# A change to a kernel

A Trainium2 kernel in raw Bass. Each change is traced through the code before it is run; then its result is given, and at the end why.

## The inputs

From the reference program:

~~~python
D_MODEL = 1024
BATCH = 1
SEQ = 1024
DEPTH = 1
CHUNK = 128
A_WIDTH = D_MODEL
A_GROUPS = 8
A_GROUP_DIM = A_WIDTH // A_GROUPS
N_HEADS = 16
HEAD_DIM = 64
B_WIDTH = N_HEADS * HEAD_DIM
DILATED_PATTERNS = ((128, 1), (512, 4), (2048, 16))
BLOCK = 128
N_BRANCHES = 2
EPS = 1e-6
NEG_INF = -1e30
IN_COLS = 3 * A_WIDTH + 4 * B_WIDTH + N_BRANCHES * D_MODEL
DEPTH_2 = 2
N_A = DEPTH_2 // 2
N_B = DEPTH_2 - N_A
EXPAND = 2
D_INNER = EXPAND * D_MODEL
SSM_HEAD_DIM = 64
SSM_HEADS = D_INNER // SSM_HEAD_DIM
N_GROUPS = 4
HEADS_PER_GROUP = SSM_HEADS // N_GROUPS
D_STATE = 128
CONV_K = 4
CONV_DIM = D_INNER + 2 * N_GROUPS * D_STATE
IN_PROJ_DIM = 2 * D_INNER + 2 * N_GROUPS * D_STATE + SSM_HEADS
DT_MIN = 0.001
DT_MAX = 0.1
SB_HEAD_DIM = 64
SB_HEADS = D_MODEL // SB_HEAD_DIM
SB_WIDTH = SB_HEADS * SB_HEAD_DIM
SB_BLOCK = 128
PLE_DIM = 256
NORM_EPS = 1e-6
_drawn_inputs = setup_inputs
def setup_inputs(seed=0):
    out = dict(first_inputs(seed))
    for name, value in second_inputs(seed + 1).items():
        if name != "x":
            out[name + "_2"] = value
    return out
def setup_inputs(seed=0):
    import zlib
    import numpy as np
    out = dict(_drawn_inputs(seed))
    spreads = {}
    factors = {'g_v': 6.271,
     'm_conv_b_2': 5.911,
     'kv_norm_2': 4.08,
     'k_norm_2': 8.0,
     's_norm_2': 4.242,
     'q_norm_2': 8.0,
     'ple_norm_2': 5.928}
    for name, (base, spread) in spreads.items():
        noise = np.random.default_rng([zlib.crc32(name.encode()), seed]).standard_normal(out[name].shape)
        drawn = base * np.exp(spread * noise) if base else spread * noise
        out[name] = __import__('jax').numpy.asarray(drawn.astype(out[name].dtype))
    for name, factor in factors.items():
        out[name] = (out[name] * factor).astype(out[name].dtype)
    return out
~~~

## The kernel

This version passes the check below. Parts that the changes do not touch are left out, as marked.

~~~python
from contextlib import ExitStack
import numpy as np
import concourse.bass as bass
from concourse import mybir
F32 = mybir.dt.float32
F32R = mybir.dt.float32r
ALU = mybir.AluOpType
ACT = mybir.ActivationFunctionType
P = 128
S = 1024
DM = 1024
KT = DM // P
# ... lines 13 to 15 left out
HEADS = 16
HD = 64
PAIRS = HEADS // 2
NEG = -1e30
GROUPS = 4
GT = 4
# ... lines 22 to 26 left out
FIRST, N_TILES = {}, 0
for _name, _n in STAGES.items():
    FIRST[_name] = N_TILES
# ... lines 30 to 32 left out
VEC, N_VEC = {}, 0
# ... lines 34 to 38 left out
class Kernel:
    def __init__(self, nc, ctx, io):
        self.nc, self.io = nc, io
        self.taken = []
        def sb(name, shape, dt=F32):
            return ctx.enter_context(nc.sbuf_tensor(name, shape, dt))
# ... lines 45 to 51 left out
        self.acc = sb("acc", [P, S])
# ... lines 53 to 57 left out
        self.w_hi = ctx.enter_context(nc.semaphore("w_hi"))
        self.w_lo = ctx.enter_context(nc.semaphore("w_lo"))
    def semaphores(self, prefix):
        def sem(name):
            self.taken.append(self.nc.alloc_semaphore(prefix + name))
            return self.taken[-1]
# ... lines 64 to 70 left out
    def load_weight(self, sp, n, s):
        sp.dma_start(self.wraw[:, s, :, :], self.io["w"][n, :, :, :]).then_inc(self.w_land[s], 16)
    def load_ahead(self, sp, stage, skip_last=False):
        n0, count = FIRST[stage], STAGES[stage]
        pairs = count // 2 - (1 if skip_last else 0)
        with sp.Fori(0, pairs) as i:
            for s in range(2):
                sp.wait_ge(self.w_lo, 2 * i + (n0 + s + 1))
                self.load_weight(sp, 2 * i + (n0 + s + 2), s)
    def split_hi(self, act, lap, s):
        act.wait_ge(self.w_land[s], 16 * lap + 16)
        act.activation(self.whi[:, s, :, :], self.wraw[:, s, :, :], ACT.Copy).then_inc(self.w_hi, 1)
    def split_lo(self, dve, lap, s):
        dve.wait_ge(self.w_hi, 2 * lap + (s + 1))
        dve.tensor_tensor(self.wlo[:, s, :, :], self.wraw[:, s, :, :],
                          self.whi[:, s, :, :].bitcast(F32), ALU.subtract).then_inc(self.w_lo, 1)
# ... lines 87 to 91 left out
    def dense(self, pe, out, s, xhi, xlo, x_ready=None):
        for k in range(KT):
            if x_ready is not None:
                pe.wait_ge(x_ready, k + 1)
            for half in range(2):
                last = self.products(pe, out[:, half * H:half * H + H], s, k, k, xhi, xlo, half,
                                     k == 0, k == KT - 1)
        return last
# ... lines 100 to 161 left out
def stage_v(K, x_sb, xhi, xlo, vN):
    nc, n0 = K.nc, FIRST["v"]
    with ExitStack() as ctx:
        sem = K.semaphores("v_")
        D = ctx.enter_context(nc.psum_tensor("v_D", [P, 2, S], F32))
        turned = ctx.enter_context(nc.psum_tensor("v_turned", [P, S], F32))
        sums = ctx.enter_context(nc.psum_tensor("v_sums", [P, H], F32))
        scaled = ctx.enter_context(nc.sbuf_tensor("v_scaled", [P, 2, S], F32))
# ... lines 170 to 172 left out
        mm, evac, gelu, vsq, vacc = sem("mm"), sem("evac"), sem("gelu"), sem("vsq"), sem("vacc")
# ... lines 174 to 287 left out
def stage_ug(K, D, xhi, xlo, vN, yhi, ylo):
    nc, io, n0 = K.nc, K.io, FIRST["ug"]
    with ExitStack() as ctx:
        sem = K.semaphores("ug_")
# ... lines 292 to 296 left out
        u, gate = K.sq[:, 0, :], K.sq[:, 1, :]
        y = K.acc[:, :]
        mm, u_scaled, g_scaled, u_gelu, g_silu = sem("mm"), sem("us"), sem("gs"), sem("gelu"), sem("silu")
        ws_land, bs_land, select_go = sem("ws_land"), sem("bs_land"), sem("select_go")
        wm_done, v_scaled, mix, biased, uy, y_done = sem("wm"), sem("vs"), sem("mix"), sem("biased"), sem("uy"), sem("y")
        y_hi, y_lo = sem("y_hi"), sem("y_lo")
        with nc.Block() as block:
# ... lines 304 to 339 left out
            def _(act):
                def group(g):
# ... lines 342 to 350 left out
                    act.activation(yhi[:, g, :], y, ACT.Copy).then_inc(y_hi, 1)
# ... lines 352 to 354 left out
            def _(dve):
# ... lines 356 to 360 left out
                def group(g, last=False):
                    gv = K.vec[:, bass.ds(g + VEC["g_v"], 1)]
                    dve.wait_ge(mm, 2 * g + 1)
# ... lines 364 to 369 left out
                    dve.scalar_tensor_tensor(m, m, gv, b, ALU.mult, ALU.add).then_inc(biased, 1)
# ... lines 371 to 375 left out
                    dve.wait_ge(mm, 2 * g + 2)
                    dve.tensor_tensor(gate, D[:, 1, :], K.R[:, :], ALU.mult).then_inc(g_scaled, 1)
                    K.split_lo(dve, g + (n0 // 2 + 1), 1)
                    dve.wait_ge(g_silu, g + 1)
                    dve.tensor_tensor(y, u, gate, ALU.mult).then_inc(y_done, 1)
                    dve.wait_ge(y_hi, g + 1)
                    dve.tensor_tensor(ylo[:, g, :], y, yhi[:, g, :].bitcast(F32), ALU.subtract).then_inc(y_lo, 1)
# ... lines 383 to 388 left out
def stage_pa(K, D, xhi, xlo, yhi, ylo, spill):
    nc, n0 = K.nc, FIRST["pa"]
    with ExitStack() as ctx:
        sem = K.semaphores("pa_")
        gate, merged = K.sq[:, 0, :], K.sq[:, 1, :]
        mm, g_scaled, g_sig, m_done, spilled = sem("mm"), sem("gs"), sem("sig"), sem("merged"), sem("spilled")
        with nc.Block() as block:
# ... lines 396 to 399 left out
            def _(pool):
                with pool.Fori(0, KT) as j:
                    pool.wait_ge(m_done, j + 2)
                    pool.dma_start(spill[j, :, :], merged).then_inc(spilled, 16)
                pool.wait_ge(spilled, 16 * KT)
            @block.tensor
            def _(pe):
                def gate_tile(j):
                    pe.wait_ge(K.w_lo, 2 * j + (n0 + 1))
                    pe.wait_ge(g_scaled, j + 1)
                    K.dense(pe, D[:, 0, :], 0, xhi, xlo).then_inc(mm, 1)
                def proj_tile(j):
                    pe.wait_ge(K.w_lo, 2 * j + (n0 + 2))
                    pe.wait_ge(m_done, j + 1)
                    K.dense(pe, D[:, 1, :], 1, yhi, ylo).then_inc(mm, 1)
                pe.sem_inc(mm, 1)
# ... lines 416 to 420 left out
            def _(act):
                def tile(j):
                    act.wait_ge(g_scaled, j + 2)
                    act.activation(gate, gate, ACT.Sigmoid).then_inc(g_sig, 1)
                    for s in range(2):
                        act.wait_ge(mm, 2 * j + s + 1)
                        K.split_hi(act, j + (n0 // 2 + 1), s)
                with act.Fori(0, KT) as j:
                    tile(j)
            @block.vector
            def _(dve):
                def tile(j):
                    dve.wait_ge(mm, 2 * j + 1)
                    dve.wait_ge(m_done, j + 1)
                    dve.tensor_tensor(gate, D[:, 0, :], K.R[:, :], ALU.mult).then_inc(g_scaled, 1)
                    K.split_lo(dve, j + (n0 // 2 + 1), 0)
                    dve.wait_ge(mm, 2 * j + 2)
                    dve.wait_ge(g_sig, j + 1)
                    if not (isinstance(j, int) and j == 0):
                        dve.wait_ge(spilled, 16 * j)
                    dve.tensor_tensor(merged, D[:, 1, :], gate, ALU.mult).then_inc(m_done, 1)
                    K.split_lo(dve, j + (n0 // 2 + 1), 1)
                for q in (g_scaled, m_done):
                    dve.sem_inc(q, 1)
                tile(0)
                with dve.Fori(1, KT) as j:
                    tile(j)
UNITS = [4, 4, 4, 3, 2, 4, 4, 3, 3, 3, 3, 2, 2, 4, 4, 3, 4, 4, 4]
N_UNITS = 4 * 2 * KT
SLOT_OF = [slot for slot, n in enumerate(UNITS) for _ in range(n)]
# ... lines 451 to 457 left out
def turns_of(slot):
    return [(u, g) for u in range(8) for g in range(U_GROUPS[u])
# ... lines 460 to 466 stand in the diff
    TK, TQ, TV, TG = range(4)
    with ExitStack() as ctx:
        sem = K.semaphores(name + "_")
        sb = lambda n, shape: ctx.enter_context(nc.sbuf_tensor(f"{name}_{n}", shape, F32))
# ... lines 471 to 475 left out
        gT, y_sb = sb("gT", [P, 2, S]), sb("y", [P, S])
        qT, kT = K.sq[:, 0, :], K.sq[:, 1, :]
# ... lines 478 to 484 left out
        vT = K.acc
# ... lines 486 to 490 left out
        dn, evac = sem("dn"), sem("evac")
        v_turn, v_hi, v_lo = sem("v_turn"), sem("v_hi"), sem("v_lo")
        qk, biased, ex = sem("qk"), sem("biased"), sem("ex")
        turn, t_hi, t_lo, pv, ri, even = sem("turn"), sem("t_hi"), sem("t_lo"), sem("pv"), sem("ri"), sem("even")
        reduce_go = sem("reduce_go")
# ... lines 496 to 502 stand in the diff
            def _(sp):
                for h in range(2):
                    sp.dma_start(bias[:, h, :], io["alibi"][h, :, :]).then_inc(b_land[h], 16)
                def pair(p):
                    for c in range(4):
# ... lines 508 to 526 stand in the diff
                    pool.wait_ge(k_hi, P_ + 1)
                    pool.sem_inc(dma_go, 1)
                    for h in range(2):
                        pool.dma_start(stack[HD - HD * h:P - HD * h, q, 2 + h, :],
                                       stack[HD * h:HD * h + HD, q, 2 + h, :]).then_inc(stacked, 16)
                def low_k(p, q):
                    pool.wait_ge(k_hi, p + 1)
                    if p > 0:
                        pool.wait_ge(even, 16 * p)
                    for h in range(2):
                        rows_h = slice(HD * h, HD * h + HD)
                        pool.tensor_tensor(k_low[rows_h, h, :], kT[rows_h, :],
                                           stack[rows_h, q, 2 + h, :].bitcast(F32), ALU.subtract).then_inc(k_lo, 1)
                        pool.wait_ge(k_lo, 2 * p + (h + 1))
                def output(p, q):
                    pool.wait_ge(y_add, 8 * p + 9)
                    pool.wait_ge(silu, p + 1)
# ... lines 544 to 556 stand in the diff
                    pool.dma_start(out[p, :, :], y_sb[:, :]).then_inc(y_left, 16)
                    pool.wait_ge(y_left, 16 * p + 16)
                    pool.sem_inc(y_free, 1)
# ... lines 560 to 562 left out
                split(0, 2)
                stack_parts(0, 0)
                low_k(0, 0)
# ... lines 566 to 575 stand in the diff
            @block.tensor
            def _(pe):
                def units(p, a, b):
                    for u in range(a, b):
                        c, half, k = u // (2 * KT), (u // KT) % 2, u % KT
                        if half == 0 and k == 0:
                            pe.wait_ge(K.w_lo, 4 * p + (n0 + c + 1))
                        if k == 0:
                            pe.wait_ge(evac, 8 * p + (2 * c + half + 1))
                        last = K.products(pe, D[:, half * H:half * H + H], c % 2, k, k, xhi, xlo, half,
                                          k == 0, k == KT - 1)
                        if k == KT - 1:
                            last.then_inc(dn, 1)
                def turn_v(p, g):
                    pe.wait_ge(evac, 8 * p + (2 * TV + g + 3))
                    if not (isinstance(p, int) and p == 0 and g == 0):
                        pe.wait_ge(v_lo, 2 * p + g)
                    for c in range(4):
                        col = (4 * g + c) * P
                        last = pe.transpose(pV[:, c * P:c * P + P], vT[:, col:col + P], K.ident[:, :])
                    last.then_inc(v_turn, 1)
                def score(p, q, r):
# ... lines 598 to 603 left out
                    for c0 in range(0, (i + 1) * P, H):
                        c1 = min(c0 + H, (i + 1) * P)
                        pe.matmul(scores[:, c0:c1], stack[:, q, h, i * P:i * P + P], stack[:, q, 2 + h, c0:c1],
                                  start=True, stop=False)
                        last = pe.matmul(scores[:, c0:c1], stack[:, q, h, i * P:i * P + P],
# ... lines 609 to 637 left out
                    last.then_inc(pv, 1)
                def pair(p, q, more):
                    u = 0
# ... lines 641 to 649 stand in the diff
                            turn_weights(p, unit, g)
                        if more and slot in (17, 18):
                            turn_v(p + 1, slot - 17)
                pe.sem_inc(pv, 2)
                pe.sem_inc(turn, 4)
                for c in range(4):
                    units(0, 16 * c, 16 * c + 16)
                for g in range(2):
                    turn_v(0, g)
# ... lines 659 to 664 stand in the diff
                    if not (isinstance(p, int) and p == 0 and c < 2):
                        act.wait_ge(dn, 8 * p + (2 * c - 2))
                    K.split_hi(act, 2 * p + (n0 // 2 + c // 2), c % 2)
# ... lines 668 to 674 left out
                def gate(p, q):
                    act.wait_ge(evac, 8 * p + 10)
                    act.activation(gT[:, q, :], gT[:, q, :], ACT.Silu).then_inc(silu, 1)
                def high(p, q, c):
                    act.wait_ge(evac, 8 * p + (2 * c + 4))
                    src, at, done = (qT, 0, q_hi) if c == TQ else (kT, 2, k_hi)
                    for h in range(2):
                        rows_h = slice(HD * h, HD * h + HD)
                        last = act.activation(stack[rows_h, q, at + h, :], src[rows_h, :], ACT.Copy)
                    last.then_inc(done, 1)
                def weights(p, r):
# ... lines 686 to 689 left out
                    act.activation(row, row, ACT.Exp, scale=-1.0,
# ... lines 691 to 703 left out
                def pair(p, q, more):
                    for slot in range(19):
# ... lines 706 to 709 left out
                        if slot < 16:
                            weights(p, slot)
                        if slot == 1:
# ... lines 713 to 727 stand in the diff
                    if more:
                        high_v(p + 1, 1 - q, 1)
                    part_y(p, 7)
# ... lines 731 to 733 left out
                high(0, 0, TQ)
# ... lines 735 to 737 left out
                for p in range(PAIRS):
                    pair(p, p % 2, p < PAIRS - 1)
            @block.vector
            def _(dve):
                def scale(p, q, c, half):
                    cols = slice(half * H, half * H + H)
                    dve.wait_ge(dn, 8 * p + (2 * c + half + 1))
                    if c == TK and not (p == 0):
                        dve.wait_ge(k_lo, 2 * p)
# ... lines 747 to 753 stand in the diff
                        dve.tensor_tensor(dst, D[:, cols], K.R[:, cols], ALU.mult).then_inc(evac, 1)
                def low_q(p, q, h):
                    dve.wait_ge(q_hi, p + 1)
                    rows_h = slice(HD * h, HD * h + HD)
                    dve.tensor_tensor(stack[HD - HD * h:P - HD * h, q, h, :], qT[rows_h, :],
                                      stack[rows_h, q, h, :].bitcast(F32), ALU.subtract).then_inc(q_lo, 1)
                def add_bias(p, r):
# ... lines 761 to 768 left out
                    dve.tensor_tensor_reduce(rows[:, ROW_AT[r]:ROW_AT[r] + n], scores[:, 0:n], bias[:, h, S - n:S],
                                             -1.0, 3e38, ALU.add, ALU.min, stat[:, r:r + 1]).then_inc(biased, 1)
# ... lines 771 to 790 left out
                def add_y(p, u):
# ... lines 792 to 796 left out
                    dve.tensor_tensor(y_sb[rows_h, 2 * P * j:2 * P * j + 2 * P], pO[rows_h, 0:2 * P],
                                      part[rows_h, :], ALU.add).then_inc(y_add, 1)
                def pair(p, q, more):
                    for slot in range(19):
                        if 1 <= slot <= 16:
                            normalise(p, slot - 1)
                        if slot in range(5, 19, 2):
                            add_y(p, slot // 2 - 2)
                        for unit, g in turns_of(slot - 1):
# ... lines 806 to 823 stand in the diff
                dve.sem_inc(biased, 1)
                dve.sem_inc(t_lo, 2)
                dve.sem_inc(y_add, 1)
                for c in range(4):
                    for half in range(2):
                        scale(0, 0, c, half)
                    if c == TQ:
                        for h in range(2):
                            low_q(0, 0, h)
                for g in range(2):
# ... lines 834 to 907 stand in the diff
        sem = K.semaphores(name + "_")
        D = ctx.enter_context(nc.psum_tensor(name + "_D", [P, 2, S], F32))
        x_hi, x_lo, mm, added, landed = sem("x_hi"), sem("x_lo"), sem("mm"), sem("added"), sem("landed")
        sq_done, acc_done = sem("sq"), sem("acc")
        src_land = [sem(f"src_land{k}") for k in range(KT // 2)]
        with nc.Block() as block:
            @block.sync
            def _(sp):
# ... lines 916 to 919 left out
                K.load_ahead(sp, name)
# ... lines 921 to 924 left out
            def _(pe):
                def tiles(i, first=False):
                    for s in range(2):
                        n = 2 * i + s
                        pe.wait_ge(K.w_lo, n + (n0 + 1))
                        if not first:
                            pe.wait_ge(added, n - 1)
                        K.dense(pe, D[:, s, :], s, xhi, xlo, x_lo if first and s == 0 else None).then_inc(mm, 1)
                tiles(0, first=True)
                with pe.Fori(1, KT // 2) as i:
                    tiles(i)
            @block.scalar
            def _(act):
# ... lines 938 to 941 left out
                def tiles(i, first=False):
                    for s in range(2):
                        n = 2 * i + s
                        act.wait_ge(mm, n + 1)
                        K.split_hi(act, i + (n0 // 2 + 1), s)
                        K.square_tile(act, K.sq[:, s, :], f_sb[:, n, :], n, added, n + 1, acc_done,
                                      first).then_inc(sq_done, 1)
# ... lines 949 to 952 left out
            def _(dve):
                def tiles(i):
                    for s in range(2):
                        n = 2 * i + s
                        dve.wait_ge(mm, n + 1)
                        dve.tensor_tensor(f_sb[:, n, :], D[:, s, :], f_sb[:, n, :], ALU.add).then_inc(added, 1)
# ... lines 959 to 973 left out
def stage_dt(K, x_sb, f_sb, xhi, xlo, dt, dte, acum, e_acum, e_end, acum_dram):
    nc, io = K.nc, K.io
    with ExitStack() as ctx:
        sem = K.semaphores("dt_")
        sb = lambda n, shape, dt=F32: ctx.enter_context(nc.sbuf_tensor("dt_" + n, shape, dt))
        D = ctx.enter_context(nc.psum_tensor("dt_D", [P, S], F32))
# ... lines 980 to 990 left out
        f_done, x_hi, x_lo, sq_done, acc_done = sem("f"), sem("x_hi"), sem("x_lo"), sem("sq"), sem("acc")
# ... lines 992 to 994 left out
        landed, h_done, l_done, mm = sem("landed"), sem("hi"), sem("lo"), sem("mm")
# ... lines 996 to 1108 left out
def stage_ssm(K, xhi, xlo, f_sb, dt, dte, acum, e_acum, e_end, acum_dram):
    nc, io, n0 = K.nc, K.io, FIRST["ssm"]
    with ExitStack() as ctx:
        sem = K.semaphores("ssm_")
        sb = lambda n, shape, dt=F32: ctx.enter_context(nc.sbuf_tensor("ssm_" + n, shape, dt))
        D = ctx.enter_context(nc.psum_tensor("ssm_D", [P, S], F32))
# ... lines 1115 to 1127 left out
        yhi = sb("yhi", [P, GT, S], F32R)
# ... lines 1129 to 1131 left out
        ylo = sb("ylo", [P, GT, S], F32R)
# ... lines 1133 to 1139 left out
        dn, evac = sem("dn"), sem("evac")
# ... lines 1141 to 1146 left out
        silu, yz, y_hi, y_lo = sem("silu"), sem("yz"), sem("y_hi"), sem("y_lo")
# ... lines 1148 to 1153 left out
        with nc.Block() as block:
# ... lines 1155 to 1179 left out
            def _(pe):
                def units(g, c, a, b):
                    for q in range(a, b):
                        half, k = q // KT, q % KT
                        if q == 0:
                            pe.wait_ge(K.w_lo, GROUP_TILES * g + (n0 + c + 1))
                        if k == 0:
                            pe.wait_ge(evac, OUTS * g + (2 * c + half + 1))
                        last = K.products(pe, D[:, half * H:half * H + H], c % 2, k, k, xhi, xlo, half,
                                          k == 0, k == KT - 1)
                        if k == KT - 1:
                            last.then_inc(dn, 1)
# ... lines 1192 to 1274 left out
            def _(act):
                def split(g, m, outs):
                    act.wait_ge(dn, OUTS * g + outs)
                    K.split_hi(act, 7 * g + (n0 // 2 + m // 2), m % 2)
                def conv_tile(c, g):
                    return (BC[:, c, :], 16 + 4 * c + g) if c < 2 else (xs[:, c - 2, :], 4 * g + (c - 2))
                def group(g):
                    for c in range(6):
                        dst, t = conv_tile(c, g)
                        act.wait_ge(evac, OUTS * g + (2 * c + 4))
                        act.activation(dst, u[:, c % 2, :], ACT.Identity,
                                       scale=K.vec[:, bass.ds(4 * t + (VEC["conv_w"] + 3), 1)],
# ... lines 1287 to 1312 left out
                    def high_y(k, cols):
                        act.sem_inc(high_go, 1)
                        return act.activation(yhi[:, k, cols], xs[:, k, cols], ACT.Copy,
                                              scale=K.vec[:, bass.ds(4 * g + (VEC["y_norm"] + k), 1)])
# ... lines 1317 to 1342 left out
            def _(dve):
                def split(g, m):
                    K.split_lo(dve, 7 * g + (n0 // 2 + m // 2), m % 2)
                def scale(g, o, dst, half):
                    cols = slice(half * H, half * H + H)
                    dve.wait_ge(dn, OUTS * g + (o + 1))
                    dve.tensor_tensor(dst[:, cols], D[:, cols], K.R[:, cols], ALU.mult).then_inc(evac, 1)
# ... lines 1350 to 1490 left out
def stage_stick(K, xhi, xlo, f_sb, f_dram, stack, out):
    nc, io = K.nc, K.io
    name = "stick"
    n0 = FIRST[name]
    TK, TV, TQ, TG = range(4)
    with ExitStack() as ctx:
        sem = K.semaphores(name + "_")
        sb = lambda n, shape: ctx.enter_context(nc.sbuf_tensor(f"{name}_{n}", shape, F32))
        ps = lambda n, cols: ctx.enter_context(nc.psum_tensor(f"{name}_{n}", [P, cols], F32))
        D = ps("D", S)
# ... lines 1501 to 1504 left out
        gT, y_sb = sb("gT", [P, 2, S]), sb("y", [P, S])
        qT = sb("qT", [P, S])
# ... lines 1507 to 1513 left out
        vT = K.acc
# ... lines 1515 to 1524 left out
        kT = K.sq[:, 0, :]
        kRaw, square, kN = K.sq[:, 0, :], K.sq[:, 1, :], K.sq[:, 1, :]
        dn, evac = sem("dn"), sem("evac")
# ... lines 1528 to 1537 left out
        f_stored, reloaded = sem("f_stored"), sem("reloaded")
        q_hi, q_lo, k_hi, k_lo, stacked = sem("q_hi"), sem("q_lo"), sem("k_hi"), sem("k_lo"), sem("stacked")
        y_left, y_free, dma_go = sem("y_left"), sem("y_free"), sem("dma_go")
        with nc.Block() as block:
# ... lines 1542 to 1561 left out
            def _(pe):
                def units(p, a, b):
                    for u in range(a, b):
                        c, half, k = u // (2 * KT), (u // KT) % 2, u % KT
                        if half == 0 and k == 0:
                            pe.wait_ge(K.w_lo, 4 * p + (n0 + c + 1))
                        if k == 0:
                            pe.wait_ge(evac, 8 * p + (2 * c + half + 1))
                        if isinstance(p, int) and p == 0 and u < KT:
                            pe.wait_ge(x_lo, k + 1)
                        last = K.products(pe, D[:, half * H:half * H + H], c % 2, k, k, xhi, xlo, half,
                                          k == 0, k == KT - 1)
                        if k == KT - 1:
                            last.then_inc(dn, 1)
# ... lines 1576 to 1690 left out
            def _(act):
                def split(p, c):
                    if not (isinstance(p, int) and p == 0 and c < 2):
                        act.wait_ge(dn, 8 * p + (2 * c - 2))
                    if not (isinstance(p, int) and p == PAIRS):
                        act.wait_ge(w_gain, 4 * p + (c + 1))
                    K.split_hi(act, 2 * p + (n0 // 2 + c // 2), c % 2)
# ... lines 1698 to 1715 left out
                def store_k(p, q, g):
                    act.wait_ge(k_back, 2 * p + (g + 1))
                    act.activation(kT[:, g * H:g * H + H], pV[:, :], ACT.Copy,
                                   scale=gains[:, 0:1]).then_inc(k_done, 1)
# ... lines 1720 to 1738 left out
                def gate(p, q):
# ... lines 1740 to 1742 left out
                def weights(p, q, r):
# ... lines 1744 to 1752 left out
                    act.activation(keep[:, r % 2, S - n:S], scores[:, 0:n], ACT.Sigmoid,
                                   scale=q_neg[:, q, col:col + 1]).then_inc(kept, 1)
                    act.activation(rows[:, ROW_AT[r]:ROW_AT[r] + n], scores[:, 0:n], ACT.Sigmoid,
                                   scale=q_pos[:, q, col:col + 1]).then_inc(sig, 1)
# ... lines 1757 to 1808 left out
            def _(dve):
                def split(p, c):
                    K.split_lo(dve, 2 * p + (n0 // 2 + c // 2), c % 2)
                def scale(p, q, c, half):
                    cols = slice(half * H, half * H + H)
                    dve.wait_ge(dn, 8 * p + (2 * c + half + 1))
                    if c == TK and not (p == 0):
                        dve.wait_ge(k_lo, 2 * p)
                    if c == TV and not (p == 0):
                        dve.wait_ge(v_turn, 2 * p)
                        dve.wait_ge(gated, p)
                    dst = {TV: vT[:, cols], TQ: qT[:, cols], TK: kRaw[:, cols], TG: gT[:, q, cols]}[c]
                    dve.tensor_tensor(dst, D[:, cols], K.R[:, cols], ALU.mult).then_inc(evac, 1)
# ... lines 1822 to 1936 left out
            def _(pool):
# ... lines 1938 to 1952 left out
                def stack_parts(p, q):
                    pool.wait_ge(k_hi, p + 1)
                    pool.sem_inc(dma_go, 1)
                    for h in range(2):
                        pool.dma_start(stack[HD - HD * h:P - HD * h, q, 2 + h, :],
                                       stack[HD * h:HD * h + HD, q, 2 + h, :]).then_inc(stacked, 16)
                def low_k(p, q):
                    pool.wait_ge(k_hi, p + 1)
                    if not (p == 0):
                        pool.wait_ge(qk, 16 * p)
                    for h in range(2):
                        rows_h = slice(HD * h, HD * h + HD)
                        pool.tensor_tensor(k_low[rows_h, h, :], kT[rows_h, :],
                                           stack[rows_h, q, 2 + h, :].bitcast(F32), ALU.subtract).then_inc(k_lo, 1)
                        pool.wait_ge(k_lo, 2 * p + (h + 1))
# ... lines 1968 to 1971 left out
                def gate(p, q):
# ... lines 1973 to 2020 left out
def weight_tiles(w):
    k, n = w.shape
    return w.reshape(k // P, P, n // P, P).transpose(2, 1, 0, 3)
def columns(v):
    return np.reshape(v, (-1, P)).T
def stage_ple(K, layer, xhi, xlo, f_sb, unused, squared, out=None):
    nc, io, name = K.nc, K.io, f"ple{layer}"
    n0 = FIRST[name]
    KP = 2
    with ExitStack() as ctx:
        sem = K.semaphores(name + "_")
        sb = lambda n, shape, dt=F32: ctx.enter_context(nc.sbuf_tensor(f"{name}_{n}", shape, dt))
        D = ctx.enter_context(nc.psum_tensor(name + "_D", [P, 2, S], F32))
# ... lines 2034 to 2037 left out
        w_hi, w_lo = sb("w_hi", [P, KT, KP, P], F32R), sb("w_lo", [P, KT, KP, P], F32R)
        gate = K.sq
# ... lines 2040 to 2042 left out
        mm, pm, scaled, sig, gated, added = sem("mm"), sem("pm"), sem("scaled"), sem("sig"), sem("gated"), sem("added")
# ... lines 2044 to 2047 left out
        with nc.Block() as block:
# ... lines 2049 to 2054 left out
            def _(pe):
                if squared:
                    K.norm_sums(pe, sums, sums_done)
                for j in range(KT):
                    s = j % 2
                    pe.wait_ge(K.w_lo, n0 + j + 1)
                    if j >= 2:
                        pe.wait_ge(added, j + 1)
                    K.dense(pe, D[:, s, :], s, xhi, xlo, x_lo if j == 0 else None).then_inc(mm, 1)
# ... lines 2064 to 2082 left out
            def _(act):
# ... lines 2084 to 2094 left out
                def tiles(i, first=False, last=False):
                    for s in range(2):
                        n = 2 * i + s
                        act.wait_ge(scaled, n + 1)
                        act.activation(gate[:, s, :], gate[:, s, :], ACT.Sigmoid).then_inc(sig, 1)
                        if not last:
                            act.wait_ge(mm, n + 1)
                            K.split_hi(act, i + (n0 // 2 + 1), s)
                        if out is None:
                            K.square_tile(act, squares[:, s, :], f_sb[:, n, :], n, added, n + 3, new_acc,
                                          first).then_inc(new_sq, 1)
# ... lines 2106 to 2110 left out
            def _(pool):
                if out is None:
                    K.sum_tiles(pool, squares, new_sq, new_acc)
                else:
                    tiles = out.rearrange("(k p) t -> k p t", p=P)
                    with pool.Fori(0, KT) as n:
# ... lines 2117 to 2120 left out
            def _(dve):
# ... lines 2122 to 2125 left out
                dve.tensor_tensor(w_lo[:, :, :, :], w_raw[:, :, :, :], w_hi[:, :, :, :].bitcast(F32),
# ... lines 2127 to 2132 left out
                def tiles(i, last=False):
                    for s in range(2):
                        n = 2 * i + s
                        dve.wait_ge(mm, n + 1)
                        dve.wait_ge(added, n + 1)
                        dve.tensor_tensor(gate[:, s, :], D[:, s, :], K.R[:, :], ALU.mult).then_inc(scaled, 1)
                        if not last:
                            K.split_lo(dve, i + (n0 // 2 + 1), s)
                        dve.wait_ge(pm, n + 1)
                        dve.wait_ge(sig, n + 1)
                        dve.tensor_tensor(gate[:, s, :], pP[:, s, :], gate[:, s, :], ALU.mult).then_inc(gated, 1)
                        dve.wait_ge(gated, n + 1)
                        dve.tensor_tensor(f_sb[:, n, :], f_sb[:, n, :], gate[:, s, :], ALU.add).then_inc(added, 1)
                with dve.Fori(0, KT // 2 - 1) as i:
                    tiles(i)
                tiles(KT // 2 - 1, last=True)
def bass_program(nc, io, out):
    with ExitStack() as ctx:
        K = Kernel(nc, ctx, io)
        def tensors(stack, *names, dt=F32):
# ... lines 2153 to 2158 stand in the diff
        ctx.callback(K.clear_semaphores)
        with ExitStack() as b1:
            with ExitStack() as shared:
                stack = shared.enter_context(nc.sbuf_tensor("stack", [P, 2, 4, S], F32R))
            f_sb, = tensors(b1, "f1")
            with ExitStack() as b2:
# ... lines 2165 to 2169 left out
                with ExitStack() as b3:
                    yhi, ylo = tensors(b3, "ya_hi", "ya_lo", dt=F32R)
                    D = b3.enter_context(nc.psum_tensor("a_D", [P, 2, S], F32))
                    stage_ug(K, D, xhi, xlo, vN, yhi, ylo)
                    stage_pa(K, D, xhi, xlo, yhi, ylo, branch_a)
# ... lines 2175 to 2183 stand in the diff
                    with ExitStack() as b4:
                        merged = f_sb
                        x1, = tensors(b4, "x1")
                        stage_residual(K, "out", merged, xhi, xlo, x1, x_dram)
# ... lines 2188 to 2190 left out
                with nc.sbuf_tensor("ple_in", [P, 4, S], F32) as unused:
                    stage_ple(K, 0, xhi, xlo, f_sb, unused, squared=False)
                K.clear_semaphores()
                stage_stick(K, xhi, xlo, f_sb, f_dram, stack, y_dram)
                with ExitStack() as b3:
                    h, = tensors(b3, "h")
                    stage_residual(K, "sout", f_sb, xhi, xlo, h, f_dram, y_dram)
                    stage_ple(K, 1, xhi, xlo, h, f_sb, squared=True, out=out)
def kernel(**inputs):
    import concourse.bacc as bacc
    from concourse.bass_utils import run_bass_kernel_spmd
    a = {k: np.asarray(v) for k, v in inputs.items()}
# ... lines 2203 to 2210 stand in the diff
        (0, channels), (channels, 2 * channels), (2 * channels, 2 * channels + state),
        (2 * channels + state, 2 * channels + 2 * state)))
    for g in range(GROUPS):
        of = slice(GT * g, GT * g + GT)
        m_out = weight_tiles(a["m_out_2"][0][GC * g:GC * g + GC]).reshape(4, 2, P, GT, P)
        weights += [b[g:g + 1], c[g:g + 1], xs[of], z[of], m_out.transpose(0, 2, 1, 3, 4).reshape(4, P, KT, P)]
    k2, v2 = weight_tiles(a["w_kv_2"]).reshape(2, 8, P, KT, P)
    q2, gate2 = weight_tiles(a["s_in_2"][0]).reshape(2, 8, P, KT, P)
    weights += [weight_tiles(a["ple_gate_2"][0]), merge(k2, v2, q2, gate2), weight_tiles(a["s_out_2"][0]),
                weight_tiles(a["ple_gate_2"][1])]
# ... lines 2221 to 2239 left out
    arrays = {
# ... lines 2241 to 2247 left out
        "w_dt": np.ascontiguousarray(weight_tiles(w_dt)[0]),
        "dt_head": np.stack([a["m_dt_bias_2"][0], a["m_A_log_2"][0]]),
# ... lines 2250 to 2259 left out
~~~

## The check

Each version is built for the chip and then run in the instruction-level simulator with its race detector on. The run must end, and the outputs must be finite and agree with the reference within bounds. A version can fail by a data race, a semaphore race, a deadlock, NaN or inf, wrong values, a read of memory that it has not written, or a refusal by the build. The simulator fills memory that was never written with NaN and refuses most reads of bytes that still belong to an earlier tile.

## Change 1, to the kernel above

~~~diff
--- before.py
+++ after.py
@@ -460,7 +460,7 @@
             if slot == 2 * u + 2 + int(g >= (U_GROUPS[u] + 1) // 2)]
 def half_done_slot(c, half):
     return SLOT_OF[(2 * c + half) * KT + KT - 1]
-def stage_attention(K, D, xhi, xlo, stack, out, y_first):
+def stage_attention(K, D, xhi, xlo, stack, out, y_first, gates):
     nc, io = K.nc, K.io
     name = "att"
     n0 = FIRST[name]
@@ -496,7 +496,7 @@
         y_part, y_add, y_out, silu = sem("y_part"), sem("y_add"), sem("y_out"), sem("silu")
         q_hi, q_lo, k_hi, k_lo, stacked = sem("q_hi"), sem("q_lo"), sem("k_hi"), sem("k_lo"), sem("stacked")
         y_left, y_free, dma_go = sem("y_left"), sem("y_free"), sem("dma_go")
-        reloaded = sem("reloaded")
+        reloaded, gates_left = sem("reloaded"), sem("gates_left")
         b_land = [sem(f"b_land{h}") for h in range(2)]
         with nc.Block() as block:
             @block.sync
@@ -508,19 +508,23 @@
                         n = 4 * p + (n0 + 4 + c)
                         sp.wait_ge(K.w_lo, n + 1)
                         K.load_weight(sp, n + 2, c % 2)
-                        if c % 2 == 1:
+                        if c % 2 == 1 and p < PAIRS - 1:
                             h = c // 2
                             sp.wait_ge(biased, 16 * p + (8 * h + 8 + 1))
                             sp.dma_start(bias[:, h, :], io["alibi"][2 * p + (2 + h), :, :]).then_inc(b_land[h], 16)
                 for c in range(4):
                     sp.wait_ge(K.w_lo, n0 + c + 1)
                     K.load_weight(sp, n0 + c + 2, c % 2)
-                for p in range(PAIRS - 1):
+                for p in range(PAIRS):
                     pair(p)
                 sp.wait_ge(qk, 16 * (PAIRS - 1))
                 sp.wait_ge(y_left, 16 * (KT // 2))
                 sp.dma_start(y_first[:, 0:KT // 2, :], out[0:KT // 2].rearrange("k p t -> p k t")).then_inc(reloaded, 16)
+                for c, tile in enumerate((kT, qT, vT[:, :], gT[:, 0, :])):
+                    sp.wait_ge(evac, 8 * PAIRS + (2 * c + 4))
+                    sp.dma_start(gates[c, :, :], tile).then_inc(gates_left, 16)
                 sp.wait_ge(reloaded, 16)
+                sp.wait_ge(gates_left, 64)
             @block.gpsimd
             def _(pool):
                 def stack_parts(P_, q):
@@ -544,13 +548,15 @@
                     pool.tensor_tensor(y_sb[:, :], y_sb[:, :], gT[:, q, :], ALU.mult).then_inc(y_out, 1)
                 def split(p, c):
                     K.split_lo(pool, 2 * p + (n0 // 2 + c // 2), c % 2)
-                def ahead(p, q):
+                def ahead(p, q, more):
                     split(p, 1)
                     split(p, 2)
-                    stack_parts(p, q)
+                    if more:
+                        stack_parts(p, q)
                     split(p, 3)
                     split(p + 1, 0)
-                    low_k(p, q)
+                    if more:
+                        low_k(p, q)
                 def store(p):
                     pool.wait_ge(y_out, p + 1)
                     pool.sem_inc(dma_go, 1)
@@ -566,10 +572,7 @@
                 split(0, 3)
                 split(1, 0)
                 for p in range(PAIRS):
-                    if p < PAIRS - 1:
-                        ahead(p + 1, (p + 1) % 2)
-                    else:
-                        split(p + 1, 1)
+                    ahead(p + 1, (p + 1) % 2, p < PAIRS - 1)
                     output(p, p % 2)
                     store(p)
                 pool.wait_ge(y_left, 16 * PAIRS)
@@ -641,9 +644,8 @@
                     for slot in range(19):
                         if slot < 16:
                             score(p, q, slot)
-                        n_units = UNITS[slot] if more else int(slot < 2 * KT)
-                        units(p + 1, u, u + n_units)
-                        u += n_units
+                        units(p + 1, u, u + UNITS[slot])
+                        u += UNITS[slot]
                         for unit, g in turns_of(slot - 1):
                             values(p, q, unit, g)
                         for unit, g in turns_of(slot):
@@ -659,6 +661,7 @@
                 pe.wait_ge(zeroed, 1)
                 for p in range(PAIRS):
                     pair(p, p % 2, p < PAIRS - 1)
+                units(PAIRS + 1, 0, 2 * KT)
             @block.scalar
             def _(act):
                 def split(p, c):
@@ -713,15 +716,15 @@
                             split(p + 1, 1)
                         if slot == 17:
                             gate(p, q)
+                        if slot == half_done_slot(0, 1) + 1:
+                            split(p + 1, 2)
+                        if slot == half_done_slot(1, 1) + 1:
+                            split(p + 1, 3)
                         if more:
-                            if slot == half_done_slot(0, 1) + 1:
-                                split(p + 1, 2)
-                            if slot == half_done_slot(1, 1) + 1:
-                                split(p + 1, 3)
                             for c in (TK, TQ):
                                 if slot == half_done_slot(c, 1) + 1:
                                     high(p + 1, 1 - q, c)
-                        if more and slot == half_done_slot(2, 1) + 1:
+                        if slot == half_done_slot(2, 1) + 1:
                             split(p + 2, 0)
                         if more and slot == 18:
                             high_v(p + 1, 1 - q, 0)
@@ -747,7 +750,7 @@
                     if c == TV and not (p == 0):
                         dve.wait_ge(v_turn, 2 * p)
                     dst = {TV: vT[:, cols], TQ: qT[:, cols], TK: kT[:, cols], TG: gT[:, q, cols]}[c]
-                    if c == TQ:
+                    if c == TQ and p < PAIRS:
                         dve.scalar_tensor_tensor(dst, D[:, cols], HD ** -0.5, K.R[:, cols],
                                                  ALU.mult, ALU.mult).then_inc(evac, 1)
                     else:
@@ -806,18 +809,18 @@
                             low_weights(p, unit, g)
                         if slot < 16:
                             add_bias(p, slot)
+                        for c in range(4):
+                            for half in range(2):
+                                if half_done_slot(c, half) + 1 == slot:
+                                    scale(p + 1, 1 - q, c, half)
                         if more:
-                            for c in range(4):
-                                for half in range(2):
-                                    if half_done_slot(c, half) + 1 == slot:
-                                        scale(p + 1, 1 - q, c, half)
                             for h in range(2):
                                 if slot == half_done_slot(TQ, 1) + 2 + h:
                                     low_q(p + 1, 1 - q, h)
                         if more and slot == 18:
                             low_v(p + 1, 1 - q, 0)
+                    scale(p + 1, 1 - q, 3, 1)
                     if more:
-                        scale(p + 1, 1 - q, 3, 1)
                         low_v(p + 1, 1 - q, 1)
                     add_y(p, 7)
                 dve.sem_inc(evac, 2)
@@ -834,74 +837,110 @@
                     low_v(0, 0, g)
                 for p in range(PAIRS):
                     pair(p, p % 2, p < PAIRS - 1)
-def stage_pb(K, D, xhi, xlo, y_dram, y, yhi, ylo, spill, merged):
-    nc, n0 = K.nc, FIRST["pb"]
+def stage_pb(K, D, xhi, xlo, y_dram, y, yhi, ylo, spill, gates, merged):
+    nc, n0 = K.nc, FIRST["pb"] + 4
+    HALF = KT // 2
     with ExitStack() as ctx:
         sem = K.semaphores("pb_")
         D2 = ctx.enter_context(nc.psum_tensor("pb_D2", [P, S], F32))
         gate, part_a = K.sq[:, 0, :], K.sq[:, 1, :]
-        y_hi, y_lo, y_land = sem("y_hi"), sem("y_lo"), [sem(f"y_land{k}") for k in range(KT // 2)]
+        loaded_gate = [K.acc[:, :], gate]
+        y_hi, y_lo, y_land = sem("y_hi"), sem("y_lo"), [sem(f"y_land{k}") for k in range(HALF)]
         mm, g_scaled, g_sig, prod, m_done, a_land = sem("mm"), sem("gs"), sem("sig"), sem("prod"), sem("merged"), sem("a_land")
+        g_land = sem("g_land")
         with nc.Block() as block:
             @block.sync
             def _(sp):
-                for k in range(KT // 2):
-                    sp.dma_start(y[:, KT // 2 + k, :], y_dram[KT // 2 + k, :, :]).then_inc(y_land[k], 16)
-                K.load_ahead(sp, "pb")
+                for k in range(HALF):
+                    sp.dma_start(y[:, HALF + k, :], y_dram[HALF + k, :, :]).then_inc(y_land[k], 16)
+                with sp.Fori(1, 7) as i:
+                    for s in range(2):
+                        sp.wait_ge(K.w_lo, 2 * i + (n0 + s - 1))
+                        K.load_weight(sp, 2 * i + (n0 + s), s)
             @block.gpsimd
             def _(pool):
-                with pool.Fori(0, KT) as j:
-                    pool.wait_ge(m_done, j + 1)
-                    pool.dma_start(part_a, spill[j, :, :]).then_inc(a_land, 16)
+                pool.dma_start(loaded_gate[0], gates[0, :, :]).then_inc(g_land, 16)
+                for i in range(KT):
+                    pool.wait_ge(m_done, i + 1)
+                    pool.dma_start(part_a, spill[(HALF + i) % KT, :, :]).then_inc(a_land, 16)
+                    if HALF <= i < KT - 1:
+                        pool.dma_start(loaded_gate[(i + 1) % 2], gates[i + 1 - HALF, :, :]).then_inc(g_land, 16)
             @block.tensor
             def _(pe):
-                def tile(j, first=False):
-                    if first:
+                def gate_tile(i):
+                    if i == 0:
                         pe.sem_inc(mm, 1)
                     else:
-                        pe.wait_ge(K.w_lo, 2 * j + (n0 + 1))
-                        pe.wait_ge(g_scaled, j)
+                        pe.wait_ge(K.w_lo, 2 * i + (n0 + 1))
+                        pe.wait_ge(g_scaled, i)
                         K.dense(pe, D[:, :], 0, xhi, xlo).then_inc(mm, 1)
-                    pe.wait_ge(K.w_lo, 2 * j + (n0 + 2))
-                    if not first:
-                        pe.wait_ge(prod, j)
-                    K.dense(pe, D2[:, :], 1, yhi, ylo, y_lo if first else None).then_inc(mm, 1)
-                tile(0, first=True)
-                with pe.Fori(1, KT) as j:
-                    tile(j)
+                def early_tile(i):
+                    pe.wait_ge(K.w_lo, 2 * i + (n0 + 2))
+                    if i >= 1:
+                        pe.wait_ge(prod, i)
+                    K.dense(pe, D2[:, :], 1, yhi, ylo, y_lo if i == 0 else None).then_inc(mm, 1)
+                def late_tile(i):
+                    pe.wait_ge(K.w_lo, n0 + HALF + i + 1)
+                    if i == HALF:
+                        pe.wait_ge(g_scaled, HALF)
+                    else:
+                        pe.wait_ge(prod, i - 1)
+                    K.dense(pe, D2[:, :] if i % 2 else D[:, :], i % 2, yhi, ylo).then_inc(mm, 1)
+                for i in range(HALF):
+                    gate_tile(i)
+                    early_tile(i)
+                for i in range(HALF, KT):
+                    late_tile(i)
             @block.scalar
             def _(act):
-                def tile(j):
-                    act.wait_ge(g_scaled, j + 1)
+                def early_tile(i):
+                    act.wait_ge(g_scaled, i + 1)
                     act.activation(gate, gate, ACT.Sigmoid).then_inc(g_sig, 1)
                     for s in range(2):
-                        act.wait_ge(mm, 2 * j + s + 1)
-                        K.split_hi(act, j + (n0 // 2 + 1), s)
+                        act.wait_ge(mm, 2 * i + s + 1)
+                        K.split_hi(act, i + (n0 // 2 + 1), s)
+                def late_tile(i):
+                    act.wait_ge(g_land, 16 * (i - HALF) + 16)
+                    act.activation(loaded_gate[i % 2], loaded_gate[i % 2], ACT.Sigmoid).then_inc(g_sig, 1)
+                    act.wait_ge(mm, HALF + i + 1)
+                    K.split_hi(act, n0 // 2 + HALF + (i - HALF) // 2 + 1, i % 2)
+                K.split_hi(act, n0 // 2, 1)
                 for k in range(KT):
-                    if k >= KT // 2:
-                        act.wait_ge(y_land[k - KT // 2], 16)
+                    if k >= HALF:
+                        act.wait_ge(y_land[k - HALF], 16)
                     K.tile_hi(act, yhi, y, k, None, y_hi)
-                with act.Fori(0, KT) as j:
-                    tile(j)
+                for i in range(HALF):
+                    early_tile(i)
+                for i in range(HALF, KT):
+                    late_tile(i)
             @block.vector
             def _(dve):
-                def tile(j):
-                    dve.wait_ge(mm, 2 * j + 1)
-                    dve.wait_ge(m_done, j + 1)
+                def merge_tile(i, tile, product):
+                    dve.wait_ge(g_sig, i + 1)
+                    dve.tensor_tensor(tile, product, tile, ALU.mult).then_inc(prod, 1)
+                    dve.wait_ge(prod, i + 1)
+                    dve.wait_ge(a_land, 16 * i + 16)
+                    dve.tensor_tensor(merged[:, (HALF + i) % KT, :], tile, part_a, ALU.add).then_inc(m_done, 1)
+                def early_tile(i):
+                    dve.wait_ge(mm, 2 * i + 1)
+                    dve.wait_ge(m_done, i + 1)
                     dve.tensor_tensor(gate, D[:, :], K.R[:, :], ALU.mult).then_inc(g_scaled, 1)
-                    K.split_lo(dve, j + (n0 // 2 + 1), 0)
-                    dve.wait_ge(mm, 2 * j + 2)
-                    dve.wait_ge(g_sig, j + 1)
-                    dve.tensor_tensor(gate, D2[:, :], gate, ALU.mult).then_inc(prod, 1)
-                    dve.wait_ge(prod, j + 1)
-                    dve.wait_ge(a_land, 16 * j + 16)
-                    dve.tensor_tensor(merged[:, j, :], gate, part_a, ALU.add).then_inc(m_done, 1)
-                    K.split_lo(dve, j + (n0 // 2 + 1), 1)
+                    K.split_lo(dve, i + (n0 // 2 + 1), 0)
+                    dve.wait_ge(mm, 2 * i + 2)
+                    merge_tile(i, gate, D2[:, :])
+                    K.split_lo(dve, i + (n0 // 2 + 1), 1)
+                def late_tile(i):
+                    dve.wait_ge(mm, HALF + i + 1)
+                    merge_tile(i, loaded_gate[i % 2], D2[:, :] if i % 2 else D[:, :])
+                    K.split_lo(dve, n0 // 2 + HALF + (i - HALF) // 2 + 1, i % 2)
                 dve.sem_inc(m_done, 1)
+                K.split_lo(dve, n0 // 2, 1)
                 for k in range(KT):
                     K.tile_lo(dve, ylo, yhi, y, k, None, y_hi, y_lo)
-                with dve.Fori(0, KT) as j:
-                    tile(j)
+                for i in range(HALF):
+                    early_tile(i)
+                for i in range(HALF, KT):
+                    late_tile(i)
 def stage_residual(K, name, src, xhi, xlo, f_sb, x_dram, src_dram=None):
     nc, n0 = K.nc, FIRST[name]
     with ExitStack() as ctx:
@@ -2153,6 +2192,7 @@
             return [stack.enter_context(nc.sbuf_tensor(n, [P, KT, S], dt)) for n in names]
         branch_a = nc.dram_tensor("branch_a", (KT, P, S), F32, kind="Internal").ap()
         y_dram = nc.dram_tensor("y_b", (KT, P, S), F32, kind="Internal").ap()
+        gates = nc.dram_tensor("gates", (4, P, S), F32, kind="Internal").ap()
         f_dram = nc.dram_tensor("f_copy", (P, KT, S), F32, kind="Internal").ap()
         acum_dram = nc.dram_tensor("acum_rows", (NC, SH, P), F32, kind="Internal").ap()
         x_dram = io["xT"].rearrange("(k p) t -> p k t", p=P)
@@ -2175,9 +2215,9 @@
                 y = f_sb
                 with ExitStack() as b3:
                     D = b3.enter_context(nc.psum_tensor("b_D", [P, S], F32))
-                    stage_attention(K, D, xhi, xlo, stack, y_dram, y)
+                    stage_attention(K, D, xhi, xlo, stack, y_dram, y, gates)
                     yhi, ylo = tensors(b3, "yb_hi", "yb_lo", dt=F32R)
-                    stage_pb(K, D, xhi, xlo, y_dram, y, yhi, ylo, branch_a, y)
+                    stage_pb(K, D, xhi, xlo, y_dram, y, yhi, ylo, branch_a, gates, y)
                 with ExitStack() as b3:
                     heads = [b3.enter_context(nc.sbuf_tensor("heads_" + n, [P, NC * SH], F32))
                              for n in ("dt", "dte", "acum", "e_acum", "e_end")]
@@ -2203,8 +2243,9 @@
     def merge(*xs):
         return np.stack(xs, 1).reshape(-1, P, KT, P)
     u, v, gate, q, k, val, b_gate, g_a, g_b = weight_tiles(a["w_in"][0]).reshape(9, 8, P, KT, P)
+    proj_b = weight_tiles(a["w_proj_b"][0])
     weights = [v, merge(u, gate), merge(g_a, weight_tiles(a["w_proj_a"][0])), merge(k, q, val, b_gate),
-               merge(g_b, weight_tiles(a["w_proj_b"][0])), weight_tiles(a["w_out"][0])]
+               g_b[0:4], merge(g_b[4:8], proj_b[4:8]), proj_b[0:4], weight_tiles(a["w_out"][0])]
     m_in = a["m_in_2"][0]
     channels, state = GROUPS * GC, GROUPS * P
     z, xs, b, c = (weight_tiles(m_in[:, i:j]) for i, j in (
~~~

### Trace

1. Hunks in order.
   - `stage_attention` gains `gates` and the semaphore `gates_left`.
   - sp runs `pair(7)`, with alibi loads only for `p < 7`. It then stores kT, qT, vT and gT[:,0] to DRAM.
   - Pool runs `ahead(8, 0, False)`, which does the splits only.
   - PE uses the full `UNITS` in pair 7, then `units(9, 0, 16)`.
   - Act runs splits (8,2), (8,3) and (9,0). Vector runs all `scale(8, 0, ...)`, and TQ goes unscaled at p = 8.
   - `stage_pb` is rebuilt with `n0 = FIRST["pb"] + 4`, `loaded_gate` over K.acc and K.sq[:,0], and the semaphore `g_land`.
   - `bass_program` adds the DRAM tensor `gates`. The host reorders the weights.

2. Weight numbering. v takes 8, ug 16, pa 16 and att 32, so att n0 = 40 and FIRST["pb"] = 72. The new order is g_b[0:4] at 72..75, g_b[4],p[4],...,g_b[7],p[7] at 76..83, p[0:4] at 84..87, and out at 88. The total is unchanged, and pb's n0 = 76 is even, so tile parity still equals slot.

3. Attention loads. sp `pair(7)` has n = 72+c. It waits w_lo 73..76 and loads tiles 74..77 into slots 0,1,0,1. Each load follows the low split of tile n in the same slot. The old alibi range, p = 0..6, is kept by `p < PAIRS - 1`.

4. Splits. Act `split(8,2)` waits dn 66 (unit c=0 done), lap 37, tile 74. `split(8,3)` waits dn 68, tile 75. `split(9,0)` waits dn 70, tile 76 at lap 38. Pool's `ahead(8)` supplies tiles 73, 74, 75 and 76, so w_lo ends at 77. Could this cycle? PE needs w_lo 73 from `ahead(7)`. It then produces dn 66, which frees the split of 74, and so on. The slots are 5, 10 and 15, as in every earlier pair. No cycle appears.

5. Evacuation counts. evac starts at 2, so `scale(8,3,1)` makes 2+64+8 = 74. `units(9,...)` waits 73 and 74, and w_lo 77: all reachable. It leaves gate tile 76 (g_b[4]) in D. The sp stores wait 64+2c+4 = 68, 70, 72 and 74, which equal the counts after both halves of each c.

6. Are the four overwritten buffers free?
   - kT: `dve.wait_ge(k_lo, 16)`, where eight low_k calls give 16.
   - vT: `v_turn` 16, from turn_v on pairs 0..7.
   - qT: `low_q(7)` gives q_lo 16, which PE waits for before the scores of pair 7, and Vector waits for their qk before it overwrites qT.
   - gT[:,0] was read by Pool's `output(6)`. `scale(8,...,3)` needs dn from a unit that waited w_lo 76, and Pool's `split(8,3)` comes after `output(6)` and `store(6)`, which waits `y_out` 7. Ordered.

7. The `stack` and f1 allocations appear to share bytes, since `shared` closes before f1 is taken. The reload of y[0:4] then lands on the q = 0 half. `qk` 112 covers pair 6, and `stack_parts`, `high` and `low_q` for p = 8 are all skipped. Nothing printed in `stage_attention` writes that half afterwards.

8. pb start. Act `split_hi(38, 1)` waits w_land for tile 77, and Vector `split_lo(38, 1)` waits w_hi 78, giving w_lo 78. sp i = 1 waits 77 and 78 and loads 78 and 79. The last trip, i = 6, loads 88 and 89, waiting 87 and 88. Tile t always follows the split of t-2.

9. Early tiles. i = 0: mm 1 by `sem_inc`, then tile 77 gives mm 2. i = 1: tile 78 waits w_lo 79 and g_scaled 1, then tile 79 waits w_lo 80 and prod 1. i = 3: tiles 82 and 83, mm 8; splits bring w_lo to 86 and m_done to 5. D of tile 0 was filled in the preceding block. Whether the block's end orders it rests on builder code not printed, and no failure can be shown there.

10. Late tiles.
   - i = 4: w_lo 85, g_scaled 4, slot 0, D, mm 9.
   - i = 5: w_lo 86, prod 4 (D2 was read by product 3), D2, mm 10.
   - i = 6: w_lo 87, prod 5. i = 7: w_lo 88, prod 6, mm 12.
   - Act waits mm 9..12 and splits laps 43, 43, 44, 44, which are tiles 86..89, as the out stage expects.
   - merged index (4+i)%8 matches the spill index, gates[i-4] and proj_b[i-4]. The values are consistent.

11. Buffer reuse of `loaded_gate`. Pool at i = 4 waits m_done 5 and writes K.sq[:,0], last read by merge 3. At i = 5 it waits m_done 6 and writes K.acc, last read by merge 4. At i = 6 it waits m_done 7. No overwrite comes early.

12. Do the `g_land` waits name particular DMAs? DMA G0 is issued at the start. G1 is issued at i = 4, once m_done ≥ 5 (merge 3). G2 is issued at i = 5, once m_done ≥ 6 (merge 4), and G3 at m_done ≥ 7. Act waits `16 * (i - HALF) + 16`: 16, 32, 48, 64. Before G1 is issued, must G0 have landed? Merges 0..3 never touch `g_land`, and Pool does not wait on it. No wait on `g_land` orders G1 after G0, but merges 0..3 wait `a_land` for part_a loads queued behind G0, and on each engine their increments land only after G0's earlier writes, so the wait for 16 is closed.

13. Now G2. It needs merge 4, which needs g_sig 5, a_land 80 and mm 9. g_sig 5 covers only G0's wait. Nothing in that chain needs G1 landed, since act's wait for 32 comes in `late_tile(5)`. G1's and G2's increments can therefore both count toward 32, and likewise G2's and G3's toward 48.

14. Could the shared Pool queue close this? The Trainium skill's DMA page says that DMAs on one queue finish on up to 16 engines independently, and that two in flight on one semaphore let a wait pass before the first has landed. Issue order alone is therefore no cover for G1 and G2, nor for G2 and G3. By contrast, `a_land` is closed: DMA i is issued only after merge i-1 waited 16*i. `y_land` and `w_land` use one semaphore per slot, and `gates_left` is waited only at its full 64.

15. Remaining checks. The new operands are SBUF fp32 with at most one PSUM input, and Pool touches only SBUF. SBUF does not grow. Two more semaphores are taken; the total cannot be formed from the printed lines.

16. Weighing. Tile numbering, counts and buffer lifetimes all close. The one open place is `g_land`: two intermediate waits, for 32 and 48, on a single semaphore with overlapping DMAs. It holds whatever the timing, because no happens-before edge separates the increments, and a race detector should report it. The stale gate read is its consequence. The forecast is a semaphore race.

Verdict before the run: it fails with a semaphore race (chance of passing: 17 in 100).

### Result

The version failed with a semaphore race.

~~~text
SemaphoreRace: Pool (I-8989) increments semaphore 198:pb_g_land from 32 to 48 and is not ordered after Activation (I-9609)'s wait for it >= 32, which can be met by Pool (I-8986) (incremented it to 32) and also by this update: on hardware the wait may pass after either.
~~~

## Trying a fix

Step 13 found it: Pool's G2 (I-8993's kind of update, 32 to 48 on `pb_g_land`, here I-8989) is unordered against Activation's wait (I-9609) for 32, meant for I-8986. Each gate load needs its predecessor landed; a Pool wait supplies that without another semaphore.

~~~diff
--- before.py
+++ after.py
@@ -865,4 +865,5 @@
                     pool.dma_start(part_a, spill[(HALF + i) % KT, :, :]).then_inc(a_land, 16)
                     if HALF <= i < KT - 1:
+                        pool.wait_ge(g_land, 16 * (i - HALF) + 16)
                         pool.dma_start(loaded_gate[(i + 1) % 2], gates[i + 1 - HALF, :, :]).then_inc(g_land, 16)
             @block.tensor
~~~

Pool now waits for 16, 32 and 48 before it issues the second, third and fourth gate load. Each later increment is thus ordered after the increments that Activation's wait counted, so neither wait can be met by a mix. The waits depend only on loads already issued, so no cycle arises, and no semaphore or space is added. What remains is a second fault in the later tiles or stages that the race hid. Chance of passing: 87 in 100.

The patched version passed the check.

The pass confirms the cure: Pool's waits for 16, 32 and 48 leave at most one gate load in flight. It does not test each wait alone, and the patched version was not run on a chip. Given up is the overlap between successive gate loads, though their buffers differ. The cause's "I-8993's kind of update" is wrong: the message names no I-8993; the update is I-8989. The try's "neither wait" miscounts: three waits of Activation, for 16, 32 and 48, are closed. `a_land` is already closed and needs no mending.

## Why change 1 failed

An increment that a wait for a count did not count is safe when it is ordered after that wait, or after the increments that the wait counted. The Trainium skill's DMA page gives the hardware side: two DMAs in flight on one semaphore can fill each other's count. Before the change, stage_pb loaded no gates and had no `g_land`. By that page a chip could apply Sigmoid to `gate` before G1 has fully landed; not run.

The trace in hindsight. The trace's forecast was right, by the right cause. Step 13 decided it: nothing up to merge 4 needs G1 landed, because "act's wait for 32 comes in `late_tile(5)`".

Step 13's last pair (G2 and G3 at 48) follows from the same reasoning, but the message does not name it; the patched version orders it.

Step 7 rested on a guess about allocation, and step 9 left the block's end to code not printed. The patched version's pass fits both, in the simulator only.

To carry over. When a change adds DMA loads with one completion semaphore and intermediate waits, check for each such wait that every increment it does not count is ordered after the wait or after the increments that it counts. With alternating buffers, a wait reached through the other buffer's consumer one step earlier does not by itself give that.
